# A change to a kernel

A Trainium2 kernel in raw Bass. Each change is traced through the code before it is run; then its result is given, and at the end why.

## The inputs

From the reference program:

~~~python
D_MODEL = 1024
BATCH = 1
SEQ = 512
DEPTH = 1
CHUNK = 64
N_MEM = 256
A_HEADS = 8
A_HEAD_DIM = 64
A_WIDTH = A_HEADS * A_HEAD_DIM
DECAY_LORA = 64
AAA_LORA = 64
GATE_LORA = 128
LNX_EPS = 64e-5
B_BLOCKS = 8
B_WIDTH = 512
B_BLOCK_DIM = B_WIDTH // B_BLOCKS
B_CONV = 4
LRU_C = 8.0
X_HEADS = 4
X_HEAD_DIM = D_MODEL // X_HEADS
D_FF = 2816
FFN_CONV = 3
NORM_EPS = 1e-6
RWKV_COLS = 3 * A_WIDTH + DECAY_LORA + AAA_LORA + GATE_LORA
P_IN = RWKV_COLS + 2 * B_WIDTH + 2 * D_MODEL
DEPTH_2 = 2
DEEPNORM_ALPHA = (2 * DEPTH_2) ** 0.25
DEEPNORM_BETA = (8 * DEPTH_2) ** -0.25
LN_EPS = 1e-5
RMS_EPS = 1e-6
NUM_BUCKETS = 32
REL_MAX_DIST = 2048
REL_HEADS = 4
GDN_HEADS = 6
GDN_DK = 128
GDN_DV = 128
GDN_CONV = 4
GDN_CHUNK = 64
GDN_QK = GDN_HEADS * GDN_DK
GDN_V = GDN_HEADS * GDN_DV
SWA_CONFIGS = ((128, 1), (512, 4), (2048, 16))
SWA_GROUPS = len(SWA_CONFIGS)
SWA_HEADS = 4
SWA_HEAD_DIM = 64
SWA_BLOCK = 128
SWA_QKV = SWA_GROUPS * SWA_HEADS * SWA_HEAD_DIM
DIFF_HEADS = 4
def setup_inputs(seed=0):
    out = dict(first_inputs(seed))
    for name, value in second_inputs(seed + 1).items():
        if name != "x":
            out[name + "_2"] = value
    return out
def setup_inputs(seed=0):
    import zlib
    import numpy as np
    out = dict(_drawn_inputs(seed))
    spreads = {}
    factors = {'k_k': 8.0,
     'k_a': 2.711,
     'lnx_g': 3.281,
     'lnx_b': 8.0,
     'conv_b_b': 3.028,
     'b_rg_a': 8.0,
     'b_rg_x': 8.0,
     'norm_x_g': 8.0,
     'norm_mem_g': 6.599,
     'ffn_conv_b': 4.787,
     'rel_bias_2': 4.539,
     'gdn_norm_w_2': 5.49,
     'diff_lambda_2': 8.0,
     'diff_norm_w_2': 6.988,
     'gla_w_gate_2': 3.25,
     'gla_b_gate_2': 8.0,
     'gla_norm_w_2': 7.445,
     'ffn_conv_b_2': 6.484}
    for name, (base, spread) in spreads.items():
        noise = np.random.default_rng([zlib.crc32(name.encode()), seed]).standard_normal(out[name].shape)
        drawn = base * np.exp(spread * noise) if base else spread * noise
        out[name] = jnp.asarray(drawn.astype(out[name].dtype))
    for name, factor in factors.items():
        out[name] = (out[name] * factor).astype(out[name].dtype)
    return out
~~~

## The kernel

This version passes the check below. Parts that the changes do not touch are left out, as marked.

~~~python
from contextlib import ExitStack, contextmanager
import math
import numpy as np
import concourse.bass as bass
from concourse import mybir
F32 = mybir.dt.float32
F32R = mybir.dt.float32r
ALU = mybir.AluOpType
ACT = mybir.ActivationFunctionType
AX_X = mybir.AxisListType.X
P = 128
S, D = 512, 1024
NT, ND = S // P, D // P
# ... lines 14 to 24 left out
SWA_GROUPS, SWA_HEADS, SWA_DIM = 3, 4, 64
SWA_DIL = 4
GLA_HEADS, GLA_TAU, GLA_SUB = 4, 16.0, 16
# ... lines 28 to 51 left out
    at = np.cumsum([0] + [len(x) for x in parts])
    which = np.concatenate(parts)
    pad = -len(which) % 512
    which = np.concatenate([which, np.full(pad, 32)])
# ... lines 56 to 62 left out
    def wait(self):
        self.eng.wait_ge(self.sem, self.n)
# ... lines 65 to 77 left out
def Memory(nc):
    with ExitStack() as stack:
        def tensor(name, *shape, dtype=F32):
            STAGES[0] += 1
            return stack.enter_context(nc.sbuf_tensor(f"{name}_{STAGES[0]}", list(shape), dtype))
        yield tensor
# ... lines 84 to 87 left out
    def at(self, name, kb, *shape, dtype=F32):
        STAGES[0] += 1
        return self.nc.alloc_sbuf_tensor_at(f"{name}_{STAGES[0]}", list(shape), dtype,
                                            offset=self.base + int(kb * 1024))
    @contextmanager
    def above(self, kb):
        STAGES[0] += 1
        with self.nc.sbuf_tensor(f"below_{STAGES[0]}", [P, self.base - self.nc.sbuf_base + int(kb * 1024)],
                                 mybir.dt.uint8):
            yield
class Weights:
    def __init__(self, nc, mem, plan, A):
# ... lines 100 to 104 left out
        self.used, self.high_done, self.low_done = (nc.alloc_semaphore(f"w_{n}") for n in ("used", "high", "low"))
        self.free = [nc.alloc_semaphore(f"bank_free{i}") for i in range(BANKS)]
        self.source, self.order, self.after, self.unit, self.groups = [], {}, {}, {}, {}
        self.begin, self.finish, self.whole, self.arrived = {}, {}, {}, [0] * RAW
# ... lines 109 to 128 left out
    def chunk(self, A, name, n, part):
        depth = A[name].shape[2]
        k = 8 * part
        kc = min(8, depth - k)
        self.order[name, n, part] = len(self.source)
        self.source.append([A[name][n, :, k:k + kc, :]])
        self.after[name, n] = len(self.source)
        if part == 0:
            self.unit[name, n] = self.units
            self.units += 1
    def rows(self, A, name, g, first, blocks, tiles):
        kc = 8 // blocks
        for part in range(blocks):
            self.order[name, g, part] = len(self.source)
            self.source.append([A[name][n, :, part * kc:(part + 1) * kc, :] for n in range(first, first + blocks)])
        self.after[name, g] = len(self.source)
# ... lines 145 to 173 left out
    def split_low(self, eng, end, on=None):
        while self.lows < min(len(self.source), end):
            c = self.lows
            eng.wait_ge(self.high_done, c + 1)
            w = self.words(c)
            (on or self.nc.vector).tensor_tensor(self.low[c % SPLIT][:, 0:w], self.raw[c % RAW][:, 0:w],
                                                 self.high[c % SPLIT][:, 0:w].bitcast(F32),
                                                 ALU.subtract).then_inc(self.low_done, 1)
            self.lows += 1
# ... lines 183 to 186 left out
    def ahead(self, name, n):
        return self.after[name, n] + SPLIT
    def wait(self, eng, name, n):
        eng.wait_ge(self.used, self.after[name, n])
    def bank(self, PS, *key):
        return PS[self.unit[key] % BANKS]
    def freed(self, ins, *key):
        return ins.then_inc(self.free[self.unit[key] % BANKS], 1)
# ... lines 195 to 204 left out
    def sums(self, pe, PS, name, group, high, low, ready=None, order=None):
        nc = self.nc
        width = high.shape[2]
        for n, part in group:
# ... lines 209 to 213 left out
        for at, j in enumerate(steps):
# ... lines 215 to 228 left out
    def sums_rows(self, pe, PS, name, g, tokens, high, low, after=None):
# ... lines 230 to 234 left out
        for part in range(blocks):
# ... lines 236 to 249 left out
class Fold:
    def __init__(self, nc, R, prefix, x, gain, high, low, sq, acc, rstd, var):
        self.nc, self.x, self.gain, self.high, self.low = nc, x, gain, high, low
        self.S = {n: R[prefix + n] for n in FOLD}
        self.sq, self.acc, self.rstd, self.var = sq, acc, rstd, var
    def act(self, act, k):
        self.nc.scalar.activation(self.high[:, k, :], self.x[:, k, :], ACT.Copy,
                                  scale=self.gain[:, k:k + 1]).then_inc(self.S["high_ok"], 1)
# ... lines 258 to 286 left out
class LayerNorm:
    def __init__(self, nc, R, prefix, x, ready, gain, minus_gain, bias, high, low, arena, PS):
        self.nc, self.x, self.ready, self.gain, self.bias, self.high, self.low = nc, x, ready, gain, bias, high, low
        self.S = {n: R[prefix + n] for n in LN}
# ... lines 291 to 295 left out
        self.half, self.mean2 = a.at("ln_half", 4, P, 512), a.at("ln_mean2", 6, P, 512)
# ... lines 297 to 348 left out
    def act_stats(self, act, C):
# ... lines 350 to 355 left out
        self.nc.scalar.activation(self.rstd[:], self.rstd[:], ACT.Exp, scale=-0.5).then_inc(self.S["rstd_ok"], 1)
# ... lines 357 to 389 left out
def region(nc, *names):
    STAGES[0] += 1
    sems = [nc.alloc_semaphore(f"{name}_{STAGES[0]}") for name in names]
    with nc.Block(no_gpsimd_drain=True) as block:
        yield block, dict(zip(names, sems, strict=True))
    nc.clear_and_free_semaphores(sems)
    nc.all_engine_barrier(sem_only=True)
def split_high(nc, act, src, high, k, done):
    nc.scalar.activation(high[:, k, :], src[:, k, :], ACT.Copy).then_inc(done, 1)
def split_low(nc, dve, src, high, low, i, k, high_done, done):
    dve.wait_ge(high_done, i + 1)
    nc.vector.tensor_tensor(low[:, k, :], src[:, k, :], high[:, k, :].bitcast(F32), ALU.subtract).then_inc(done, 1)
def trios(blocks):
    return [[(n, 0) for n in blocks[0:3]]] + [[(n, 0)] for n in blocks[3:]]
# ... lines 404 to 410 stand in the diff
            out_ready, own), Memory(nc) as mem:
        L = [mem(f"logits{i}", P, width) for i in range(2)]
        PT = [mem(f"probs_turned{i}", P, width) for i in range(2)]
# ... lines 414 to 423 stand in the diff
                it, par = items[t], t % 2
                pe.wait_ge(probs_ready, t + 1)
                if t:
                    pe.wait_ge(turned_sb, t)
                for j in range(len(it["values"])):
                    last = nc.tensor.transpose(PS[4 + j // 4][:, (j % 4) * P:(j % 4 + 1) * P],
                                               L[par][:, j * P:(j + 1) * P], C["ident"][:])
                last.then_inc(turned, 1)
            def pv(t):
# ... lines 433 to 436 left out
                p0, rows, _ = it["out"]
# ... lines 438 to 461 left out
        def _(dve):
            steps = Steps(dve, own)
            def weigh(t):
# ... lines 465 to 469 left out
                if more:
# ... lines 471 to 473 left out
                    steps.wait()
# ... lines 475 to 479 left out
            for t in range(N + 1):
                if t < N:
                    it, par = items[t], t % 2
                    dve.wait_ge(scores_ready, t + 1)
                    if t >= 2:
                        dve.wait_ge(turned, t - 1)
                    for i, (c, w, bank, pc, bias) in enumerate(it["logits"]):
                        dst, src = L[par][:, c:c + w], PS[2 * par + bank][:, pc:pc + w]
                        if bias is None:
                            ins = nc.vector.tensor_scalar(dst, src, it["scale"], None, ALU.mult)
                        else:
                            ins = nc.vector.scalar_tensor_tensor(dst, src, it["scale"], bias, ALU.mult, ALU.add)
# ... lines 492 to 495 left out
                    steps.wait()
# ... lines 497 to 499 left out
                    steps.wait()
# ... lines 501 to 506 left out
        def _(act):
            for t in range(N + 2):
                if t < N:
                    it, par = items[t], t % 2
                    act.wait_ge(max_ready, t + 1)
                    for i, (a, b) in enumerate(it["softmaxes"]):
                        ins = nc.scalar.activation(L[par][:, a:b], L[par][:, a:b], ACT.Exp, bias=nmax[:, par, i:i + 1],
                                                   accum_out=tot[:, par, i:i + 1])
                    ins.then_inc(exp_ready, 1)
                if 1 <= t <= N:
                    par, n = (t - 1) % 2, len(items[t - 1]["values"])
                    act.wait_ge(turned, t)
# ... lines 519 to 525 left out
                if t >= 2:
                    it, par = items[t - 2], t % 2
                    p0, rows, dst = it["out"]
                    act.wait_ge(pv_ready, t - 1)
                    src = PS[6 + par][p0:p0 + rows, 0:it.get("parts", 1) * P]
                    if it.get("parts", 1) > 1:
                        src = src.rearrange("p (a b) -> p a b", b=P)
                    nc.scalar.activation(dst, src, ACT.Copy).then_inc(out_ready, 1)
            act.wait_ge(out_ready, N)
def chunk(n):
    return slice(n * P, (n + 1) * P)
def causal_conv(nc, steps, dst, src, taps, bias, width):
    last = taps.shape[1] - 1
    steps.one(nc.vector.tensor_scalar(dst, src, taps[:, last:last + 1], bias, ALU.mult, ALU.add)
              if bias is not None else nc.vector.tensor_scalar(dst, src, taps[:, last:last + 1], None, ALU.mult))
    for j in range(1, last + 1):
        ins = nc.vector.scalar_tensor_tensor(dst[:, j:], src[:, 0:width - j], taps[:, last - j:last - j + 1],
# ... lines 543 to 547 left out
def mixer_region(nc, C, W, PS, A, E, x, constants, scratch, bias_row, rows_stored, gates, keep):
    M, KN, BV, YB = (keep[n] for n in ("M", "KN", "BV", "YB"))
# ... lines 550 to 559 left out
    L = scratch.shape[2]
    table, hot, rows = E.at("table", 63, 33, SWA_HEADS), E.at("hot", 28, 33, L), E.at("rows", 52, SWA_HEADS, L)
# ... lines 562 to 574 left out
        def _(sp):
            sp.dma_start(table[0:32, :], A["rel_bias"]).then_inc(R["tables"], 16)
            sp.dma_start(hot[:], A["one_hot"]).then_inc(R["tables"], 16)
            sp.dma_start(C["norm_mix_g"][:], A["norm_mix_g"]).then_inc(R["gain"], 16)
            for k in range(ND):
                sp.dma_start(x[:, k, :], A["x"][:, k, :]).then_inc(R[f"x{k}"], 16)
            W.load(sp, RAW)
            for dst, name in early:
                sp.dma_start(dst[:], A[name]).then_inc(R["constants"], 16)
            for dst, src in constants:
                sp.dma_start(dst, src).then_inc(R["constants"], 16)
            W.load(sp, W.end("mix_gate_b") + SPLIT + RAW)
            for b in range(4):
                sp.wait_ge(R[f"out{b}"], 16 * 2 * ND // 4)
# ... lines 589 to 787 left out
            def unit(j):
                dve.wait_ge(R["k_norm"], j + 1)
                p = norm[j % 2]
                steps.one(nc.vector.tensor_scalar(p[:], p[:], 1e-12, None, ALU.max))
                steps.one(nc.vector.reciprocal(p[:], p[:]))
                nc.vector.tensor_tensor(KN[:, j, :], KN[:, j, :], p[:], ALU.mult).then_inc(R["kn_done"], 1)
# ... lines 794 to 870 left out
    _, at = one_hot_positions()
    long = scratch.shape[2]
    near, far = [], []
# ... lines 874 to 880 left out
def merge_region(nc, C, W, PS, A, E, x, gates, keep):
    M, YB, Y = (keep[n] for n in ("M", "YB", "Y"))
    q, k, v = keep["q"], keep["k"], keep["v"]
    g_lora = E.at("g_lora", 24, P, A_WIDTH)
    mem, rows = E.at("mem_raw", 92, P, ND, NMEM), E.at("k_rows", 28, P, 2, ND, P)
# ... lines 886 to 897 left out
    with region(nc, "mem_in", "x_in", "g_in", "a_in", "b_in", "squashed", "mean", "centred", "bonus", "valued", "y_sq",
# ... lines 899 to 903 left out
        def _(sp):
            sp.dma_start(mem[:], A["mem"]).then_inc(R["mem_in"], 16)
            sp.dma_start(g_lora[:], A["g_lora"]).then_inc(R["g_in"], 16)
            sp.dma_start(SA[:], gates[0]).then_inc(R["a_in"], 16)
            sp.dma_start(x[:], A["x"]).then_inc(R["x_in"], 16)
            W.load(sp, W.end("cq") + SPLIT + RAW)
# ... lines 910 to 930 left out
            def turn(b, bank):
                for i in range(2):
                    for t in range(2):
                        last = nc.tensor.transpose(PS[bank][:, chunk(2 * i + t)], rows[:, t, 2 * b + i, :],
                                                   C["ident"][:])
                last.then_inc(R["turned"], 1)
# ... lines 937 to 1005 left out
        def _(act):
            W.split_high(act, c0 + SPLIT)
            act.wait_ge(R["mem_in"], 16)
            for kk in range(ND):
                nc.scalar.activation(mem_high[:, kk, :], mem[:, kk, :], ACT.Copy,
                                     scale=C["norm_mem_g"][:, kk:kk + 1]).then_inc(R["mem_high"], 1)
# ... lines 1012 to 1029 left out
            def turned(b, bank):
# ... lines 1031 to 1098 left out
        def _(dve):
# ... lines 1100 to 1145 left out
            for n in range(ND):
                W.split_low(dve, W.ahead("branch_b", n))
                W.wait(dve, "branch_a", n)
# ... lines 1149 to 1154 left out
                W.wait(dve, "branch_b", n)
# ... lines 1156 to 1172 left out
            for n in range(ND):
                W.split_low(dve, W.ahead("mix_out", n))
                W.wait(dve, "mix_out", n)
# ... lines 1176 to 1182 left out
            for n in range(ND):
                W.split_low(dve, W.ahead("cq", n))
                W.wait(dve, "cq", n)
# ... lines 1186 to 1188 left out
        def _(pool):
            for kk in range(ND - 1):
                pool.wait_ge(R["mem_sq"], kk + 1)
                if kk == 0:
                    nc.gpsimd.tensor_copy(mem_acc[:], mem_sq[0][:]).then_inc(R["mem_acc"], 1)
                else:
                    pool.wait_ge(R["mem_acc"], kk)
                    nc.gpsimd.tensor_tensor(mem_acc[:], mem_acc[:], mem_sq[kk % 2][:], ALU.add).then_inc(
# ... lines 1197 to 1202 stand in the diff
    MT, TT, MRB = ([E.at(n, kb + 4 * i, P, H, P) for i in range(2)] for n, kb in (("m_ab", 52), ("tt", 60), ("m_rb", 96)))
    T, BT, W1, MAK, MRK = (E.at(n, kb, P, H, P) for n, kb in (("t", 76), ("bt", 80), ("w1", 84), ("m_ak", 88), ("m_rk", 92)))
    VT, KET, BET, RI = ([E.at(n, kb + 2 * i, P, A_WIDTH) for i in range(2)] for n, kb in (
        ("v_rows", 104), ("k_end_rows", 108), ("b_end_rows", 112), ("rhs_inside", 116)))
    R_, U = E.at("rhs", 120, P, A_WIDTH), E.at("delta", 122, P, A_WIDTH)
    X0, X2, X3, X5 = (E.at(n, kb, P, NA, P) for n, kb in (("x0", 124), ("x2", 126), ("x3", 128), ("x5", 130)))
    mask, ST, gend = E.at("level_mask", 132, P, LEVELS, P), E.at("state", 24, P, NA, P), E.at("gend", 135.5, P, NT, NA)
    w_gd, w_ba, prod, e = (E.at(n, kb, *s) for n, kb, s in (
        ("w_gd", 120, (P, ND, 16)), ("w_ba", 121, (P, ND, 2 * GDN_HEADS)), ("prod", 122, (64, 2)), ("e", 122.25, (P, 2))))
    def at(n, g):
        return G * n + g + 1
# ... lines 1214 to 1223 left out
    with region(nc, "a_sums", "t_sums", "tt_sums", "w_ready", "t_ready", "tt_ready", "masked", "v_turned", "ab", "ak", "rk_scored",
# ... lines 1225 to 1229 left out
        def _(sp):
            sp.dma_start(mask[:], A["level_mask"]).then_inc(R["mask_in"], 16)
            sp.dma_start(w_gd[:], A["w_gd"]).then_inc(R["gates_in"], 16)
            sp.dma_start(w_ba[:], A["w_ba"]).then_inc(R["gates_in"], 16)
        @block.tensor
        def _(pe):
# ... lines 1236 to 1239 left out
                    last = nc.tensor.transpose(PS[7][:, chunk(j)], M[:, 8 + j, chunk(n)], C["ident"][:])
# ... lines 1241 to 1293 left out
                    last = nc.tensor.transpose(PS[6 + g][:, chunk(i)], TT[n % 2][:, N * g + i, :], C["ident"][:])
                last.then_inc(R["t_turned"], 1)
            def turn_ends(n, i):
                pe.wait_ge(R["t0"], at(n, i))
                pe.wait_ge(R["be" if i else "ke"], n + 1)
                for j in range(NA):
                    src = X3[:, j, :] if i else M[:, 4 + j, chunk(n)]
                    last = nc.tensor.transpose(PS[6 + i][:, chunk(j)], src, C["ident"][:])
# ... lines 1302 to 1434 left out
            def values(n):
                act.wait_ge(R["v_turned"], n + 1)
                if n >= 2:
                    act.wait_ge(R["s4"], n - 1)
                nc.scalar.activation(VT[n % 2][:], PS[7][:], ACT.Copy).then_inc(R["vt"], 1)
# ... lines 1440 to 1724 left out
                nc.gpsimd.tensor_tensor(X3[:], BV[:, :, t], X3[:], ALU.mult).then_inc(R["be"], 1)
# ... lines 1726 to 1750 left out
    mask, pick, ST = keep["level_mask"], keep["pick"], E.at("state", 131.5, P, H, P)
# ... lines 1752 to 1757 left out
    def at(n, g):
        return G * n + g + 1
# ... lines 1760 to 1780 left out
                    nc.tensor.matmul(PS[6][:, 384:384 + H], GAM[:, chunk(n)], C["ident"][0:H, 0:H], start=True, stop=True)
                    last = nc.tensor.matmul(PS[6][:, 384 + H:384 + 2 * H], BETA[:, chunk(n)], C["ident"][0:H, 0:H],
                                            start=True, stop=True)
# ... lines 1784 to 1815 left out
                    last = nc.tensor.transpose(PS[6 + g][:, o], QKVZ[:, H + h, chunk(n)], C["ident"][:])
# ... lines 1817 to 1820 left out
                    last = nc.tensor.transpose(PS[6 + g][:, o], QKVZ[:, 2 * H + h, chunk(n)], C["ident"][:])
# ... lines 1822 to 1826 left out
                    last = nc.tensor.transpose(PS[6 + g][:, o], TT[n % 2][:, h, :], C["ident"][:])
# ... lines 1828 to 2105 left out
            def scores(n, g):
                a, b = heads[g]
                dve.wait_ge(R["kq"], at(n, g))
                dve.wait_ge(R["decm"], at(n, g))
                if n >= 2:
                    dve.wait_ge(R["s3"], at(n - 2, g))
                nc.vector.tensor_tensor(QK[n % 2][:, a:b, :], wide(6 + g), DEC[:, a:b, :], ALU.mult).then_inc(R["qk"], 1)
# ... lines 2113 to 2121 left out
                nc.vector.tensor_tensor(of(1, n, g), of(1, n, g), EG[:, a:b, :], ALU.mult).then_inc(R["kb"], 1)
# ... lines 2123 to 2192 left out
            nc.vector.tensor_tensor(O[:, 0:H, done], O[:, 0:H, done], rs[:, :, done], ALU.mult).then_inc(R["final"], 1)
            dve.wait_ge(R["rstd"], 2)
            nc.vector.tensor_tensor(O[:, 0:H, end], O[:, 0:H, end], rs[:, :, end], ALU.mult).then_inc(R["final"], 1)
# ... lines 2196 to 2242 left out
        self.nc, self.S, self.first = nc, R, first
# ... lines 2244 to 2262 left out
        v, S, cu = self.nc.vector, self.S, self.CU[:, :, chunk(n)]
# ... lines 2264 to 2266 left out
        near = [P, 2, subs, GLA_SUB]
# ... lines 2268 to 2280 left out
        a, S, b = self.nc.scalar, self.S, self.steps(n, 7)
# ... lines 2282 to 2294 left out
        g, S, t = self.nc.gpsimd, self.S, chunk(n)
# ... lines 2296 to 2300 left out
        near = wide[:].rearrange("p (i r) -> p i r", r=2 * P + GLA_SUB)[:, :, 0:2 * P].rearrange(
            "p i (j t) -> p i j t", t=P)[:, :, :, 0:GLA_SUB]
# ... lines 2303 to 2325 left out
    qk, vd, QKR, vg, TZ = (keep[n] for n in ("qk", "vd", "QKR", "vg", "TZ"))
    L, PT = [E.at("logits", kb, P, 2 * S) for kb in (88, 92)], [E.at("probs_turned", kb, P, S) for kb in (104.5, 106.5)]
# ... lines 2328 to 2330 left out
    nmax, tot = E.at("nmax", 128, P, 2, 2), E.at("tot", 128.125, P, 2, 2)
    N, GH, DH = 4 * NT, GLA_HEADS, 4
# ... lines 2333 to 2349 left out
            def turn(t):
                c = t % NT
                pe.wait_ge(R["probs"], t + 1)
                if t:
                    pe.wait_ge(R["turned_sb"], t)
                for j in range(c + 1):
                    last = nc.tensor.transpose(PS[4][:, chunk(j)], L[t % 2][:, chunk(j)], C["ident"][:])
                last.then_inc(R["turned"], 1)
# ... lines 2358 to 2382 left out
                    last = nc.tensor.transpose(PS[5][:, chunk(g)], AM[:, g // 2, g % 2, :], C["ident"][:])
# ... lines 2384 to 2389 left out
                    last = nc.tensor.transpose(PS[5][:, chunk(j)], keys.KE[n % 2][:, j, :], C["ident"][:])
# ... lines 2391 to 2456 left out
            def exponentials(t):
                _, _, w = tile_of(t)
                act.wait_ge(R["max"], t + 1)
                for i in range(2):
                    a = L[t % 2][:, i * w:(i + 1) * w]
                    ins = nc.scalar.activation(a, a, ACT.Exp, bias=nmax[:, t % 2, i:i + 1], accum_out=tot[:, t % 2, i:i + 1])
                ins.then_inc(R["exp"], 1)
# ... lines 2464 to 2469 left out
            def out(t):
                hd, c, _ = tile_of(t)
                act.wait_ge(R["pv"], t + 1)
                nc.scalar.activation(O[:, hd, chunk(c)], PS[6 + t % 2][:, 0:P], ACT.Copy).then_inc(R["out"], 1)
# ... lines 2474 to 2548 left out
            def logits(t):
                hd, c, w = tile_of(t)
                p = t % 2
                dve.wait_ge(R["scores"], t + 1)
                if t >= 2:
                    dve.wait_ge(R["turned"], t - 1)
                bias = TZ[:, hd, 384 - c * P:384 - c * P + w]
                steps(nc.vector.scalar_tensor_tensor(L[p][:, 0:w], PS[2 * p][:, 0:w], 64 ** -0.5, bias, ALU.mult, ALU.add))
                nc.vector.scalar_tensor_tensor(L[p][:, w:2 * w], PS[2 * p + 1][:, 0:w], 64 ** -0.5, bias, ALU.mult,
                                               ALU.add).then_inc(R["logits"], 1)
                steps.wait()
                steps(nc.vector.reduce_max(nmax[:, p, 0:1], L[p][:, 0:w], AX_X))
                dve.wait_ge(R["logits"], t + 1)
                steps(nc.vector.reduce_max(nmax[:, p, 1:2], L[p][:, w:2 * w], AX_X))
                steps.wait()
                nc.vector.tensor_scalar(nmax[:, p, :], nmax[:, p, :], -1.0, None, ALU.mult).then_inc(R["max"], 1)
# ... lines 2565 to 2617 left out
                nc.vector.tensor_tensor(o, o, QKR[:, h, :], ALU.mult).then_inc(R["final"], 1)
            dve.wait_ge(R["final"], GH)
        @block.gpsimd
        def _(pool):
            nc.gpsimd.memset(ST[:], 0.0).then_inc(R["cleared"], 1)
            nc.gpsimd.memset(keys.wide[1][:, 0:16 * P], 0.0).then_inc(R["cleared"], 1)
            for t in (keys.QB[1], keys.QB[2], keys.QS[1]):
                nc.gpsimd.memset(t[:], 0.0).then_inc(R["cleared"], 1)
            pool.wait_ge(R["cleared"], 5)
            for n in range(1, NT):
                if n >= 2:
                    pool.wait_ge(R["s_sums"], n - 1)
                keys.pool(pool, n)
def residual_region(nc, C, W, PS, A, x, o, keep):
# ... lines 2632 to 2637 left out
    sq2, acc2, rstd2 = [A.at("sq2", kb, P, S) for kb in (8, 10)], A.at("acc2", 12, P, S), keep["rstd"]
    qk, vs, QKVZ, BETA, GAM = keep["qk"], keep["vs"], keep["QKVZ"], keep["BETA"], keep["GAM"]
# ... lines 2640 to 2642 left out
    taps, bias = C["ffn_conv_w"], C["ffn_conv_b"]
    with region(nc, "o_high", "o_low", "gate_ready", "conved", "silu", "squared", "summed", "sum_read", "head_ln",
# ... lines 2645 to 2649 left out
        def _(sp):
            W.load(sp, W.end("swa_v") + SPLIT + RAW)
        @block.tensor
        def _(pe):
# ... lines 2654 to 2687 left out
            for t in range(NT):
                nc.tensor.matmul(PS[6][:, t:t + 1], rstd2[0:1, chunk(t)], C["ones"][0:1, 0:1], start=True, stop=True)
                turn = nc.tensor.matmul(PS[6][:, NT + t:NT + t + 1], by_token[0:1, t, :], C["ones"][0:1, 0:1],
                                        start=True, stop=True)
            turn.then_inc(R["cols"], 1)
# ... lines 2693 to 2696 left out
        def _(act):
# ... lines 2698 to 2719 left out
            def head_rstd(a, b):
# ... lines 2721 to 2725 left out
                nc.scalar.activation(rs[:], rs[:], ACT.Exp, scale=-0.5).then_inc(R["head_rstd"], 1)
# ... lines 2727 to 2759 left out
            nc.scalar.activation(e[:], e[:], ACT.Exp, scale=-1.0).then_inc(R["gate_act"], 1)
            W.split_high(act, W.ahead("swa_qk", 5))
            nc.scalar.activation(BETA[:], BETA[:], ACT.Sigmoid)
            W.split_high(act, W.ahead("swa_qk", 6))
            act.wait_ge(R["gate_dve"], 1)
            nc.scalar.activation(e[:], e[:], ACT.Ln).then_inc(R["gate_act"], 1)
            for n in range(7, 12):
                W.split_high(act, W.ahead("swa_qk", n))
            act.wait_ge(R["cols"], 1)
# ... lines 2769 to 2783 stand in the diff
                        vs[:, first:first + blocks, t, :],
                        W.bank(PS, "swa_v", gr, t)[:, 0:blocks * P].rearrange("p (n f) -> p n f", f=P), ACT.Copy,
# ... lines 2786 to 2792 stand in the diff
            W.split_low(dve, W.first("co") + SPLIT)
            for k in range(ND):
                split_low(nc, dve, o, high_o, low_o, k, k, R["o_high"], R["o_low"])
            def add_to_x(name, n):
                W.split_low(dve, W.ahead(name, n))
                W.wait(dve, name, n)
                W.freed(nc.vector.tensor_tensor(x[:, n, :], x[:, n, :], W.bank(PS, name, n)[:], ALU.add), name, n)
# ... lines 2800 to 2810 left out
            for i in range(NF):
                W.split_low(dve, W.ahead("ffn_in", 2 * i))
                W.wait(dve, "ffn_in", 2 * i)
# ... lines 2814 to 2823 left out
                W.wait(dve, "ffn_in", 2 * i + 1)
# ... lines 2825 to 2837 left out
            def scaled_to(t, name, n):
                W.split_low(dve, W.ahead(name, n))
                W.wait(dve, name, n)
                W.freed(nc.vector.tensor_tensor(t, W.bank(PS, name, n)[:], rstd2[:], ALU.mult), name, n)
# ... lines 2842 to 2846 left out
            for n in range(24):
# ... lines 2848 to 2853 left out
                        R["conved"], 1)
                else:
                    scaled_to(QKVZ[:, n, :], "gdn_in", n)
                if 17 <= n < 20:
                    b = 2 * (n - 17)
# ... lines 2859 to 2866 stand in the diff
                if n == 4:
                    dve.wait_ge(R["gates"], 1)
                    nc.vector.tensor_tensor(BETA[:], PS[6][0:GDN_HEADS, :], rstd2[0:GDN_HEADS, :], ALU.mult).then_inc(
                        R["gates_scaled"], 1)
                    nc.vector.tensor_tensor(z[:], PS[7][0:GDN_HEADS, :], rstd2[0:GDN_HEADS, :], ALU.mult).then_inc(
# ... lines 2872 to 2886 left out
                if n >= 4:
                    k = n - 4
                    nc.vector.scalar_tensor_tensor(x[:, k, :], x[:, k, :], C["norm_final_g"][:, k:k + 1], rstd2[:],
                                                   ALU.mult, ALU.mult).then_inc(R["final"], 1)
            for gr in range(2):
                W.split_low(dve, W.ahead("swa_v", gr))
            dve.wait_ge(R["final"], ND)
            W.emptied(dve, "swa_qk", 12)
        @block.gpsimd
        def _(pool):
            for k in range(ND - 1):
                ffn_norm.pool(pool, k)
            for k in range(ND - 1):
                last_norm.pool(pool, k)
def layer_region(nc, C, W, PS, A, x, O, layer, odd=None, out=None, late=None):
# ... lines 2902 to 2906 left out
    taps, bias = C["ffn_conv_w2"][:, layer, :, :], C["ffn_conv_b2"][:, layer, :]
    keys, order = None, [4, 5, 6, 7, 0, 1, 2, 3] if late else list(range(8))
    with region(nc, "o_high", "o_low", "act_ready", "product", "f_high", "f_low", "own", "biases", "gd", "gd_ok", "gate_in",
# ... lines 2910 to 2919 left out
        def _(sp):
            W.load(sp, (W.end("diff_v") if odd else W.end(ffn_out)) + SPLIT + RAW)
            if out is not None:
                for k in range(ND):
                    sp.wait_ge(R["b_x_final"], k + 1)
                    sp.dma_start(out[:, k, :], x[:, k, :]).then_inc(R["stored"], 16)
                sp.wait_ge(R["stored"], 16 * ND)
# ... lines 2927 to 2962 left out
        def _(act):
            W.split_high(act, W.first(mixed) + SPLIT)
            for i, k in enumerate(order):
                if late and i == 2:
                    nc.scalar.activation(late[:, 0:4, :], late[:, 0:4, :], ACT.Exp, scale=-0.5).then_inc(R["o_rstd"], 1)
# ... lines 2968 to 2994 left out
            def rows(name, dst):
# ... lines 2996 to 3000 left out
            for n in range(8):
                W.split_high(act, W.ahead("gla_qkr", n))
                W.wait(act, "gla_qkr", n)
                if n < 2:
                    W.freed(nc.scalar.activation(odd["QKR"][:, n, :], W.bank(PS, "gla_qkr", n)[:], ACT.Copy,
                                                 scale=64 ** -0.5), "gla_qkr", n)
# ... lines 3007 to 3122 left out
        def _(pool):
            def norm_in(norm, final):
                norm.pool_half(pool)
                for k in range(ND - 1):
                    norm.pool(pool, k)
                if final:
                    for k in range(ND):
                        norm.pool_final(pool, k)
            norm_in(norm_a, True)
            norm_in(norm_b, bool(odd))
            if odd:
                nc.gpsimd.memset(keys.wide[0][:, 0:16 * P], 0.0).then_inc(R["cleared"], 1)
                nc.gpsimd.memset(keys.QB[0][:], 0.0).then_inc(R["cleared"], 1)
                nc.gpsimd.memset(keys.QS[0][:], 0.0).then_inc(R["cleared"], 1)
                pool.wait_ge(R["cleared"], 3)
                for n in range(4):
                    W.evacuated(pool, "gla_qkr", n)
                keys.pool(pool, 0)
                pool.wait_ge(R["prods"], 14)
# ... lines 3142 to 3170 left out
def build(nc, A, out, scratch):
    with Memory(nc) as keep, ExitStack() as banks:
        PS = [banks.enter_context(nc.psum_tensor(f"bank{i}", [P, 512], F32)) for i in range(8)]
        W = Weights(nc, keep, PROJECTIONS, A)
        x = keep("x", P, ND, S)
        C, constants = {}, []
# ... lines 3177 to 3185 left out
        E = Arena(nc)
        gate_a, gate_b = (nc.dram_tensor(n, (P, ND, S), F32, kind="Internal").ap() for n in ("gate_a", "gate_b"))
        bias_row = nc.dram_tensor("bias_row", (SWA_HEADS, scratch.shape[2]), F32, kind="Internal").ap()
        rows_stored = nc.alloc_semaphore("bias_rows_stored")
# ... lines 3190 to 3192 left out
        M, KN, BV, YB = (first[n] for n in ("M", "KN", "BV", "YB"))
# ... lines 3194 to 3199 left out
        with E.above(104):
            items = []
            for hd in range(X_HEADS):
                for t in range(NT):
                    items.append({
                        "scores": [(0, 0, q[:, 2 * hd + i, chunk(t)], k[:, 2 * hd + i, :], i == 0, i == 1)
                                   for i in range(2)],
                        "logits": [(0, NMEM, 0, 0, None)], "scale": (D // X_HEADS) ** -0.5,
                        "softmaxes": [(0, NMEM)],
                        "values": [lambda part, hd=hd, j=j: v[:, 2 * hd + part, j, :] for j in range(2)],
                        "parts": 2, "out": (0, P, o[:, 2 * hd:2 * hd + 2, chunk(t)]),
                    })
            attention(nc, C, PS, items, NMEM, v)
        qk, vs, QKVZ = E.at("swa_qk", 68, P, 12, S), E.at("swa_v", 92, P, 6, NT, P), E.at("qkvz", 16, P, 24, S)
        BETA, GAM = E.at("beta", 64, GDN_HEADS, S), E.at("gam", 66, GDN_HEADS, S)
        G0, G12 = E.at("g0_bias", 1, P, SWA_HEADS, G0_W), E.at("g12_bias", 104, P, SWA_HEADS, 2, P)
# ... lines 3216 to 3246 stand in the diff
        QKR, vg, GD = E.at("gla_qkr", 40, P, 8, S), E.at("gla_v", 56, P, 4, NT, P), E.at("g_d", 64, 16, S)
        keys, spread = ChunkKeys.places(E, QKR), E.at("until_spread", 5, P, 2 * P)
        layer_region(nc, C, W, PS, E, x, OE, 0, odd={
            "qk": qk, "vd": vd, "QKR": QKR, "vg": vg, "GD": GD, "keys": keys, "gla_gate": A["gla_gate"], "biases": far,
            "spread": spread})
        odd_mixer_region(nc, C, PS, E, OD, {"qk": qk, "vd": vd, "QKR": QKR, "vg": vg, "keys": keys, "TZ": TZ, "spread": spread})
        layer_region(nc, C, W, PS, E, x, OD, 1, out=out, late=qk)
# ... lines 3254 to 3273 left out
def shape_constants():
# ... lines 3275 to 3280 left out
    pick = np.zeros((GDN_HEADS, GDN_HEADS, P), f)
    for h in range(GDN_HEADS):
        pick[h, h] = 1
# ... lines 3284 to 3291 left out
def kernel(**inputs):
    import concourse.bacc as _bacc
    from concourse.bass_utils import run_bass_kernel_spmd as _run
    I = {k: np.asarray(v) for k, v in inputs.items()}
# ... lines 3296 to 3307 left out
        "swa_qk": tiled(even[:, 3072 + g:3072 + g + 1536]), "swa_v": tiled(even[:, 3072 + g + 1536:]),
# ... lines 3309 to 3336 left out
    arrays, A = {}, {}
    for name, v in a.items():
        arrays[f"in_{name}_dram"] = np.ascontiguousarray(v)
        A[name] = nc.dram_tensor(f"in_{name}_dram", v.shape, F32, kind="ExternalInput").ap()
    out = nc.dram_tensor("out_0_dram", (P, ND, S), F32, kind="ExternalOutput").ap()
    scratch = nc.dram_tensor("bias_rows", (SWA_HEADS, P, a["one_hot"].shape[1]), F32, kind="Internal").ap()
# ... lines 3343 to 3346 left out
~~~

## The check

Each version is built for the chip and then run in the instruction-level simulator with its race detector on. The run must end, and the outputs must be finite and agree with the reference within bounds. A version can fail by a data race, a semaphore race, a deadlock, NaN or inf, wrong values, a read of memory that it has not written, or a refusal by the build. The simulator fills memory that was never written with NaN and refuses most reads of bytes that still belong to an earlier tile.

## Change 1, to the kernel above

~~~diff
--- before.py
+++ after.py
@@ -404,7 +404,7 @@
 def deep_blocks():
     return [[(0, 0)], [(0, 1)], [(1, 0)], [(1, 1)], [(0, 2), (1, 2)]] + [
         [(n, part)] for n in range(2, ND) for part in range(3)]
-def attention(nc, C, PS, items, width, values, loads=(), loaded=None):
+def attention(nc, C, PS, items, width, values):
     with stage(nc, "scores_ready", "logits_ready", "max_ready", "exp_ready", "probs_ready", "turned", "turned_sb",
                "pv_ready", "out_ready", "own") as (
             block, scores_ready, logits_ready, max_ready, exp_ready, probs_ready, turned, turned_sb, pv_ready,
@@ -414,10 +414,6 @@
         nmax = mem("nmax", P, 2, 2)
         tot = mem("tot", P, 2, 2)
         N = len(items)
-        @block.sync
-        def _(sp):
-            for dst, src in loads:
-                sp.dma_start(dst, src).then_inc(loaded, 16)
         @block.tensor
         def _(pe):
             def turn(t):
@@ -1197,6 +1193,151 @@
                         R["mem_acc"], 1)
             for kk in range(ND - 1):
                 norm.pool(pool, kk)
+def window_region(nc, C, PS, E, qk, vs, G0, G12, O, biases, masks, loaded):
+    cls = qk[:].rearrange("p k (i r) -> p k i r", r=SWA_DIL)
+    L = [E.at("window_logits", kb, P, 2, S + 2 * P) for kb in (108, 114)]
+    PT = [E.at("window_turned", kb, P, S) for kb in (120, 122, 9.25)]
+    OT = E.at("window_rows", 131.5, P, SWA_DIL, P)
+    near, nmax, tot, inv = (E.at(n, 133.5 + kb, P, 2, 2) for n, kb in (("near", 0), ("nmax", 0.03125), ("tot", 0.0625), ("inv", 0.09375)))
+    N, PARTS = 2 * SWA_DIL, 6
+    def unit(u):
+        return u // SWA_DIL, u % SWA_DIL
+    def half(h):
+        return slice(64 * h, 64 * h + 64)
+    with region(nc, "bias", "scores", "near", "logits", "exp", "turned", "copied", "copied_last", "inv", "values", "rows", "final",
+                "o") as (block, R):
+        @block.sync
+        def _(sp):
+            for dst, src in biases:
+                sp.dma_start(dst, src).then_inc(R["bias"], 16)
+            for dst, src in masks:
+                sp.dma_start(dst, src).then_inc(loaded, 16)
+        @block.tensor
+        def _(pe):
+            def scores(u):
+                b, r = unit(u)
+                if u:
+                    pe.wait_ge(R["logits"], 2 * u)
+                for h in range(2):
+                    o = half(h)
+                    nc.tensor.matmul(PS[2 * h][:], cls[o, b, :, r], qk[o, 6 + b, :], start=True, stop=True)
+                for g in (1, 2):
+                    for h in range(2):
+                        o = half(h)
+                        last = nc.tensor.matmul(PS[2 * h + 1][:, chunk(g - 1)], cls[o, 2 * g + b, :, r],
+                                                cls[o, 6 + 2 * g + b, :, r], start=True, stop=True)
+                last.then_inc(R["scores"], 1)
+            def turn(u):
+                if u:
+                    pe.wait_ge(R["copied"], 2 * u)
+                    pe.wait_ge(R["copied_last"], u)
+                for q in range(2 * PARTS):
+                    if q % PARTS == 0:
+                        pe.wait_ge(R["exp"], 2 * u + q // PARTS + 1)
+                    last = nc.tensor.transpose(PS[4 + q // 4][:, chunk(q % 4)], L[u % 2][:, q // PARTS, chunk(q % PARTS)],
+                                               C["ident"][:])
+                    if q % 4 == 3:
+                        last.then_inc(R["turned"], 1)
+            def values(u):
+                b, r = unit(u)
+                if u:
+                    pe.wait_ge(R["rows"], u)
+                if u and r == 0:
+                    pe.wait_ge(R["o"], b)
+                pe.wait_ge(R["copied"], 2 * u + 2)
+                pe.wait_ge(R["copied_last"], u + 1)
+                for h in range(2):
+                    o = half(h)
+                    for j in range(PARTS):
+                        q = PARTS * h + j
+                        v = vs[:, b, j, o] if j < NT else vs[:, 2 * (j - NT + 1) + b, r, o]
+                        last = nc.tensor.matmul(PS[7][:, o], PT[q // 4][:, chunk(q % 4)], v, start=j == 0, stop=j == PARTS - 1)
+                last.then_inc(R["values"], 1)
+            def finish(b):
+                pe.wait_ge(R["rows"], SWA_DIL * (b + 1))
+                for i in range(SWA_DIL):
+                    last = nc.tensor.transpose(PS[7][:, chunk(i)], OT[:, i, :], C["ident"][:])
+                last.then_inc(R["final"], 1)
+            for u in range(N + 2):
+                if u < N:
+                    scores(u)
+                if u >= 2:
+                    values(u - 2)
+                if 1 <= u <= N:
+                    turn(u - 1)
+                if u >= 2 and (u - 2) % SWA_DIL == SWA_DIL - 1:
+                    finish((u - 2) // SWA_DIL)
+        @block.scalar
+        def _(act):
+            def copies(u):
+                for i in range(2):
+                    act.wait_ge(R["turned"], 3 * u + i + 1)
+                    nc.scalar.activation(PT[i][:], PS[4 + i][:], ACT.Copy).then_inc(R["copied"], 1)
+            def exponentials(u):
+                if u >= 2:
+                    act.wait_ge(R["inv"], u - 1)
+                for h in range(2):
+                    act.wait_ge(R["logits"], 2 * u + h + 1)
+                    a = L[u % 2][:, h, :]
+                    nc.scalar.activation(a, a, ACT.Exp, scale=-1.0, bias=nmax[:, u % 2, h:h + 1],
+                                         accum_out=tot[:, u % 2, h:h + 1]).then_inc(R["exp"], 1)
+            for u in range(N + 2):
+                if 1 <= u <= N:
+                    copies(u - 1)
+                if u < N:
+                    exponentials(u)
+                if u >= 2 and (u - 2) % SWA_DIL == SWA_DIL - 1:
+                    b = (u - 2) // SWA_DIL
+                    act.wait_ge(R["final"], b + 1)
+                    nc.scalar.activation(O[:, 6 + b, :].rearrange("p (i r) -> p r i", r=SWA_DIL),
+                                         PS[7][:].rearrange("p (r i) -> p r i", r=SWA_DIL), ACT.Copy).then_inc(R["o"], 1)
+            act.wait_ge(R["o"], 2)
+        @block.vector
+        def _(dve):
+            def logits(u):
+                b, r = unit(u)
+                p = u % 2
+                dve.wait_ge(R["scores"], u + 1)
+                if u >= 2:
+                    dve.wait_ge(R["turned"], 3 * (u - 1))
+                for h in range(2):
+                    hd = 2 * b + h
+                    nc.vector.tensor_tensor_reduce(L[p][:, h, 0:S], PS[2 * h][:], G0[:, hd, 3 - r:3 - r + S], -1.0, 3e38,
+                                                   ALU.add, ALU.min, near[:, p, h:h + 1]).then_inc(R["near"], 1)
+                if r == 0:
+                    dve.wait_ge(R["bias"], 16 * 4 * (b + 1))
+                for h in range(2):
+                    hd = 2 * b + h
+                    dve.wait_ge(R["near"], 2 * u + h + 1)
+                    nc.vector.tensor_tensor_reduce(L[p][:, h, S:], PS[2 * h + 1][:, 0:2 * P],
+                                                   G12[:, hd, :, :].rearrange("p g t -> p (g t)"), -1.0, near[:, p, h:h + 1],
+                                                   ALU.add, ALU.min, nmax[:, p, h:h + 1]).then_inc(R["logits"], 1)
+            def out(u):
+                b, r = unit(u)
+                dve.wait_ge(R["inv"], u + 1)
+                dve.wait_ge(R["values"], u + 1)
+                if r == 0 and b:
+                    dve.wait_ge(R["final"], b)
+                nc.vector.tensor_tensor(OT[:, r, :].rearrange("p (h v) -> p h v", h=2),
+                                        PS[7][:, 0:P].rearrange("p (h v) -> p h v", h=2),
+                                        inv[:, u % 2, :, None].broadcast_to([P, 2, 64]), ALU.mult).then_inc(R["rows"], 1)
+            def last_copy(u):
+                dve.wait_ge(R["turned"], 3 * u + 3)
+                nc.vector.tensor_copy(PT[2][:], PS[6][:]).then_inc(R["copied_last"], 1)
+            def inverse(u):
+                dve.wait_ge(R["exp"], 2 * u + 2)
+                if u >= 2:
+                    dve.wait_ge(R["rows"], u - 1)
+                nc.vector.reciprocal(inv[:, u % 2, :], tot[:, u % 2, :]).then_inc(R["inv"], 1)
+            for u in range(N + 2):
+                if u < N:
+                    logits(u)
+                if u >= 2:
+                    out(u - 2)
+                if 1 <= u <= N:
+                    last_copy(u - 1)
+                    inverse(u - 1)
+            dve.wait_ge(R["rows"], N)
 def first_recurrence_region(nc, C, PS, A, E, x, M, KN, BV, Y):
     H, G, N = A_HEADS, 2, A_HEADS // 2
     LD, CU = x[:, 0:NA, :], x[:, NA:2 * NA, :]
@@ -2769,15 +2910,12 @@
             nc.scalar.activation(keep["cols"][:], PS[6][:, 0:2 * NT], ACT.Copy).then_inc(R["cols_ok"], 1)
             act.wait_ge(R["gate_dve"], 5)
             act.wait_ge(keep["rows_stored"], 16 * SWA_HEADS)
-            for dst, src in keep["biases"][0]:
+            for dst, src in keep["biases"]:
                 act.dma_start(dst, src).then_inc(R["biases"], 16)
             act.wait_ge(R["cols_ok"], 1)
             for gr, (first, blocks, tiles) in enumerate(W.groups["swa_v"]):
                 W.split_high(act, W.ahead("swa_v", gr))
                 W.wait(act, "swa_v", gr)
-                if gr:
-                    for dst, src in keep["biases"][1]:
-                        act.dma_start(dst, src).then_inc(R["biases"], 16)
                 for t in range(tiles):
                     c = t if gr == 0 else NT + t
                     W.freed(nc.scalar.activation(
@@ -2786,7 +2924,7 @@
                         scale=keep["cols"][:, c:c + 1]), "swa_v", gr, t)
             for t in range(NT):
                 W.evacuated(act, "swa_v", 1, t)
-            act.wait_ge(R["biases"], 16 * 3 * SWA_HEADS)
+            act.wait_ge(R["biases"], 16 * SWA_HEADS)
         @block.vector
         def _(dve):
             steps = Steps(dve, R["own"])
@@ -2859,8 +2997,16 @@
                     scale_head(b)
                     scale_head(b + 1)
             dve.wait_ge(R["last_sq_ok"], ND)
+            def scaled_query(n):
+                W.split_low(dve, W.ahead("swa_qk", n))
+                W.wait(dve, "swa_qk", n)
+                W.freed(nc.vector.scalar_tensor_tensor(qk[:, n, :], W.bank(PS, "swa_qk", n)[:], SWA_DIM ** -0.5, rstd2[:],
+                                                       ALU.mult, ALU.mult), "swa_qk", n)
             for n in range(12):
-                scaled_to(qk[:, n, :], "swa_qk", n)
+                if n < 6:
+                    scaled_query(n)
+                else:
+                    scaled_to(qk[:, n, :], "swa_qk", n)
                 if 1 <= n < 4:
                     scale_head(GDN_HEADS + 2 * n - 2)
                     scale_head(GDN_HEADS + 2 * n - 1)
@@ -3216,31 +3362,15 @@
         TZ = E.at("full_bias", 66, P, SWA_HEADS, TZ_W)
         near, far = bias_cuts(scratch, G0, G12, TZ)
         residual_region(nc, C, W, PS, E, x, o, {
-            "rows_stored": rows_stored, "biases": (near[0::3], near[1::3] + near[2::3]), "BETA": BETA, "GAM": GAM,
+            "rows_stored": rows_stored, "biases": near[0::3], "BETA": BETA, "GAM": GAM,
             "qk": qk, "vs": vs, "QKVZ": QKVZ, "rstd": E.at("rstd_last", 14, P, S),
             "cols": E.at("rstd_cols", 0, P, 2 * NT)})
         OE = E.at("o_even", 0, P, 8, S)
         level_mask, pick = E.at("level_mask", 125, P, LEVELS, P), E.at("pick", 128.5, GDN_HEADS, GDN_HEADS, P)
         loaded = nc.alloc_semaphore("masks_loaded")
-        with E.above(108), Memory(nc) as m2:
-            OB = OE[:, 6:8, :].rearrange("p k (i r) -> p k i r", r=SWA_DIL)
-            cls = qk[:].rearrange("p k (i r) -> p k i r", r=SWA_DIL)
-            items = []
-            for hd in range(SWA_HEADS):
-                b, o = hd // 2, slice(64 * (hd % 2), 64 * (hd % 2) + 64)
-                for r in range(SWA_DIL):
-                    items.append({
-                        "scores": [(0, 0, cls[o, b, :, r], qk[o, 6 + b, :], True, True)] + [
-                            (1, (g - 1) * P, cls[o, 2 * g + b, :, r], cls[o, 6 + 2 * g + b, :, r], True, True)
-                            for g in (1, 2)],
-                        "logits": [(0, S, 0, 0, G0[:, hd, 3 - r:3 - r + S]),
-                                   (S, P, 1, 0, G12[:, hd, 0, :]), (S + P, P, 1, P, G12[:, hd, 1, :])],
-                        "scale": SWA_DIM ** -0.5, "softmaxes": [(0, S + 2 * P)],
-                        "values": [lambda part, j=j, b=b, o=o: vs[:, b, j, o] for j in range(NT)] + [
-                            lambda part, g=g, b=b, r=r, o=o: vs[:, 2 * g + b, r, o] for g in (1, 2)],
-                        "out": (o.start, 64, OB[o, b, :, r]),
-                    })
-            attention(nc, C, PS, items, S + 2 * P, vs, [(level_mask[:], A["level_mask"]), (pick[:], A["pick"])], loaded)
+        pairs = near[1::3] + near[2::3]
+        window_region(nc, C, PS, E, qk, vs, G0, G12, OE, [pairs[i + 4 * j] for i in range(4) for j in range(2)],
+                      [(level_mask[:], A["level_mask"]), (pick[:], A["pick"])], loaded)
         recurrence_region(nc, C, PS, E, QKVZ, BETA, GAM, OE, {"level_mask": level_mask, "pick": pick, "loaded": loaded})
         OD = E.at("o_odd", 0, P, 8, S)
         qk, vd = E.at("diff_qk", 16, P, 8, S), E.at("diff_v", 32, P, 4, NT, P)
~~~

### Trace

1. Hunks in order.
 - `attention` loses `loads`, `loaded` and its sync block.
 - `window_region` is new: logits L at 108/114, PT at 120/122/9.25, OT at 131.5, four small tiles from 133.5, PSUM banks 0–7, and 13 semaphores.
 - The residual scalar stream: `keep["biases"]` is now one list, the second list's DMAs are removed, and the final wait becomes `16 * SWA_HEADS`.
 - The residual vector stream: `qk` blocks 0–5 are scaled by `SWA_DIM ** -0.5`.
 - `build`: passes `near[0::3]`, drops the item list, and calls `window_region` with eight G12 loads and two mask loads.

2. Removed loads. The masks were issued by `attention` onto `loaded`; now `window_region` issues them with `sp.dma_start(dst, src).then_inc(loaded, 16)`. The consumer still gets `"loaded": loaded` and the same total of 32. In the residual, four DMAs remain and 64 is the full count. The G12 loads moved after that region, so `rows_stored` has already been waited on there and the region's barrier separates the two. This closes.

3. Space, in KiB from the arena base.
 - L: 2·768·4 = 6 KiB each, 108–114 and 114–120.
 - PT: 120–122, 122–124 and 9.25–11.25.
 - `level_mask` starts at 125, `pick` is 128.5–131.5, OT is 131.5–133.5.
 - The small tiles take 16 bytes at 32-byte spacing.
 - G12 is 104–108, `vs` 92–104, `qk` 68–92.
 - G0 starts at 1. The largest index used is 3+512, so 515 columns would be 4·515·4 = 8240 bytes, ending near 9.05; G0_W itself is left out.
 - PT[2] lies inside O blocks 4 and 5, while this region writes only O blocks 6 and 7, at 12–16.
 No overlap is shown. The earlier arena already reached `gend` at 135.5.

4. Arithmetic. Are the logits right with a factor of -1? On the argument order, `tensor_tensor_reduce(..., -1.0, 3e38, ALU.add, ALU.min, near)` gives -(score+bias) and its minimum. The second call seeds the minimum with `near`, so `nmax` is -max. Then `ACT.Exp, scale=-1.0, bias=nmax` is exp(score+bias-max). The old scale applied to scores only; now it sits in query blocks 0–5, and keys are blocks 6–11 (`qk[o, 6 + b, :]`, `6 + 2 * g + b`). The values match. Each reduce has one PSUM and one SBUF tensor, which the Trainium skill's PSUM page permits.

5. PSUM groups. `scores` puts h=0 in banks 0 and 1, h=1 in banks 2 and 3, so the two row halves never share a bank. Columns 0:128 and 128:256 of bank 1 are single closed matmuls. In `values`, bank 7 columns 0:64 finish at j=5 before `start=j == 0` for columns 64:128. Clearing the bits leaves the finished data intact. This closes.

6. Bank reuse. `scores(u)` waits for `logits` 2u, covering all four bank reads of u-1, since each logits instruction also follows its `near`. `turn(u)` waits for `copied` 2u and `copied_last` u. `values(u)` waits for `rows` u, and at u=4 for `o` 1. `finish(0)` waits for `rows` 4. Banks 4–7 are protected.

7. Tile reuse. L[p], `near` and `nmax` are rewritten at u after `turned` 3(u-1), meaning unit u-2 was turned and hence exponentiated. `tot` waits for `inv` u-1, so unit u-2 was read. `inv` waits for `rows` u-1. PT is overwritten only after `turned` of a `turn` that follows the previous `values` on TensorE, whose matmuls complete in program order. OT row 0 at u=4 waits for `final` 1. All close.

8. Deadlock.
 - Trip u=0: scores, both logits, both exponentials; nothing circular.
 - Trip u=5: TensorE runs scores(5) after `logits` 10, values(3), turn(4) after `exp` 10 and `copied` 8, then finish(0) on `rows` 4. VectorE runs logits(5) on `scores` 6 and `turned` 12, then out(3) on `inv` 4 and `values` 4. ScalarE then serves `final` 1.
 - Trip u=6: values(4) needs `o` 1, already on the way. out(4) at VectorE needs `final` 1.
 - Trip u=9: finish(1) needs `rows` 8 from out(7), then ScalarE raises `o` to 2.
 No cycle.

9. Output layout. OT[i, r, 64h+v] transposed gives PS[7][64h+v, 128r+i], written through `"p (i r) -> p r i"`, matching the old `OB[o, b, :, r]`.

10. Bias loads. `pairs[i + 4 * j]` orders the eight as head 0 g1, head 0 g2, head 1 and so on, so b=0 needs the first four. The sync block issues all eight with no wait between: `sp.dma_start(dst, src).then_inc(R["bias"], 16)`, total 128. VectorE waits at u=0: `dve.wait_ge(R["bias"], 16 * 4 * (b + 1))`, which is 64. Does 64 mean the first four landed?

11. The Trainium skill's DMA page says it does not: completion is not FIFO per issuing engine. When DMAs in flight share one semaphore, a later DMA's per-engine increments can fill an earlier one's count. With HWDGE, the sequencer may even post 16-k at once. DMAs 5–8 (heads 2 and 3) are in flight while 64 is awaited, so it can be reached with part of head 0 or 1 missing. Nothing else separates DMA 4 from DMA 5.

12. The same suspicion elsewhere. At u=4 the wait is 128, the full total, and sound. `biases` in the residual and `loaded` use full totals. Existing code gives separate semaphores to separately awaited loads, as in `R[f"x{k}"]`. So the 64 wait is the only partial one added. The G12 read at u=0 is also unordered with its load as a consequence, but the wait itself is the ambiguous object.

13. Weighing. Layout, PSUM, arithmetic and progress close. The one fault is the intermediate wait of 64 on a semaphore that eight concurrent DMAs raise by 128. It is in the program on every schedule and is met at the first unit. The forecast is a semaphore race at the `bias` wait; a stale G12 read, as a data race, is the lesser alternative.

Verdict before the run: it fails with a semaphore race (chance of passing: 13 in 100).

### Result

The version failed with a semaphore race.

~~~text
SemaphoreRace: DVE (I-12575) waits for semaphore $114 bias_230 >= 64, which can be met by SP (I-12169) (incremented it to 16), SP (I-12170) (incremented it to 32), SP (I-12171) (incremented it to 48), SP (I-12172) (incremented it to 64) and also by SP (I-12173) (incremented it to 80), SP (I-12174) (incremented it to 96), SP (I-12175) (incremented it to 112), SP (I-12176) (incremented it to 128): on hardware the wait may pass after either.
~~~

## Trying a fix

Steps 10 and 11 found it: the DVE wait for `bias_230 >= 64` is `dve.wait_ge(R["bias"], 16 * 4 * (b + 1))` at `b == 0`. SP's first four increments, 16 to 64, are meant; its other four, 80 to 128, are ordered after neither wait nor those.

~~~diff
--- before.py
+++ after.py
@@ -1205,10 +1205,10 @@
     def half(h):
         return slice(64 * h, 64 * h + 64)
-    with region(nc, "bias", "scores", "near", "logits", "exp", "turned", "copied", "copied_last", "inv", "values", "rows", "final",
+    with region(nc, "bias0", "bias1", "scores", "near", "logits", "exp", "turned", "copied", "copied_last", "inv", "values", "rows", "final",
                 "o") as (block, R):
         @block.sync
         def _(sp):
-            for dst, src in biases:
-                sp.dma_start(dst, src).then_inc(R["bias"], 16)
+            for i, (dst, src) in enumerate(biases):
+                sp.dma_start(dst, src).then_inc(R[f"bias{i // 4}"], 16)
             for dst, src in masks:
                 sp.dma_start(dst, src).then_inc(loaded, 16)
@@ -1306,5 +1306,5 @@
                                                    ALU.add, ALU.min, near[:, p, h:h + 1]).then_inc(R["near"], 1)
                 if r == 0:
-                    dve.wait_ge(R["bias"], 16 * 4 * (b + 1))
+                    dve.wait_ge(R[f"bias{b}"], 16 * 4)
                 for h in range(2):
                     hd = 2 * b + h
~~~

Each semaphore now receives four DMAs, and each wait asks for its full 64, so no later load can stand in for an awaited one. `bias0` covers heads 0 and 1, `bias1` heads 2 and 3, and both are awaited before the region clears them. The cost is one more semaphore; no tile moves. The remaining risk is a data race or a value fault in `window_region` that the first error hid; the trace's other steps make that the smaller chance. Chance of passing: 84 in 100.

The patched version passed the check.

The run confirms that the patched version passes in the simulator; it was not run on a chip. The patch cures the fault: each wait now asks for the whole total of its semaphore. It gives up no overlap and no part of the change, and takes one more semaphore. A wait on SP for 64 between the fourth and fifth loads would also do, but would hold back the later loads. The hunks depend on one another and ran together.

## Why change 1 failed

The rule is in the Trainium skill's DMA page: a transfer's engines finish independently, completion is not FIFO per issuing engine, and a later DMA's increments can fill an earlier one's count. Before the change, the residual region's scalar stream waited for all twelve loads, `16 * 3 * SWA_HEADS`, before `attention` began.

On a chip the faulty version could read part of G12 for heads 0 and 1 before it landed and give wrong logits (not run); the same page reports stale reads measured on trn2 under such sharing.

The trace in hindsight. Step 11 decided it, after step 10 counted 64 out of 128; both hold. The result confirms a semaphore race at the `bias` wait. The unordered G12 read, named in step 12 as a consequence, is closed in the patched version, because the read now follows a full count. Step 2 rested on left-out lines for the wait on `loaded`, and steps 2 and 10 took the order of `near` from a body not printed; step 4 guessed the argument order of `tensor_tensor_reduce`. The patched version's pass, with those lines unchanged, supports them in the simulator.

To carry over. When several DMAs in flight raise one semaphore, compare each wait with the total of all those that can be in flight by then: a wait for less than that total does not show that the first ones landed, so each group awaited separately needs its own semaphore, or a wait by the issuing engine before the next group.
